# A change to a kernel

A Trainium2 kernel in Tile. Each change is traced through the code before it is run; then its result is given, and at the end why.

## The inputs

From the reference program:

~~~python
D_MODEL = 1024
BATCH = 1
SEQ = 512
DEPTH = 2
D_SSD = D_MODEL
SSD_HEADDIM = 64
SSD_HEADS = D_SSD // SSD_HEADDIM
SSD_GROUPS = 4
SSD_HPG = SSD_HEADS // SSD_GROUPS
D_STATE = 128
SSD_CONV = 4
CHUNK = 128
D_FOX = D_MODEL
FOX_HEADDIM = 64
FOX_HEADS = D_FOX // FOX_HEADDIM
Q_BLOCK = 128
D_MIX = D_SSD + D_FOX
EVEN_SIZES = (D_MIX, D_SSD + 2 * SSD_GROUPS * D_STATE, SSD_HEADS, D_FOX, D_FOX, D_FOX, FOX_HEADS)
EVEN_IN = D_MIX + D_SSD + 2 * SSD_GROUPS * D_STATE + SSD_HEADS + 3 * D_FOX + FOX_HEADS
D_CONV = 2 * D_MODEL
CONV_WIDTH = 31
ODD_IN = 3 * D_CONV
N_EVEN = (DEPTH + 1) // 2
N_ODD = DEPTH // 2
EPS = 1e-6
kernel_name = "hybrid_ssd_fox_conformer_trunk"
_drawn_inputs = setup_inputs
def setup_inputs(seed: int = 0) -> dict:
    key = jax.random.key(seed)
    ks = jax.random.split(key, 20)
    f32 = jnp.float32
    def nrm(k, shape, scale):
        return jax.random.normal(k, shape, f32) * scale
    def gain(k, shape):
        return 1.0 + 0.02 * jax.random.normal(k, shape, f32)
    ne, no = N_EVEN, N_ODD
    x = jax.random.normal(ks[0], (BATCH, SEQ, D_MODEL), f32)
    dt0 = jnp.exp(jax.random.uniform(ks[5], (ne, SSD_HEADS), f32, minval=math.log(1e-3), maxval=math.log(1e-1)))
    e_dt_bias = dt0 + jnp.log(-jnp.expm1(-dt0))
    e_a_log = jnp.log(jax.random.uniform(ks[6], (ne, SSD_HEADS), f32, minval=1.0, maxval=16.0))
    return {
        "x": x,
        "e_norm_pre": gain(ks[1], (ne, D_MODEL)),
        "e_w_in": nrm(ks[2], (ne, D_MODEL, EVEN_IN), D_MODEL ** -0.5),
        "e_conv_w": nrm(ks[3], (ne, SSD_CONV, D_SSD + 2 * SSD_GROUPS * D_STATE), SSD_CONV ** -0.5),
        "e_conv_b": nrm(ks[4], (ne, D_SSD + 2 * SSD_GROUPS * D_STATE), 0.02),
        "e_dt_bias": e_dt_bias,
        "e_a_log": e_a_log,
        "e_d_skip": 1.0 + 0.1 * jax.random.normal(ks[7], (ne, SSD_HEADS), f32),
        "e_fgate_b": jax.random.uniform(ks[8], (ne, FOX_HEADS), f32, minval=1.0, maxval=6.0),
        "e_ssd_norm": gain(ks[9], (ne, D_SSD)),
        "e_w_out": nrm(ks[10], (ne, D_MIX, D_MODEL), D_MIX ** -0.5),
        "e_norm_post": gain(ks[11], (ne, D_MODEL)),
        "o_norm_pre": gain(ks[12], (no, D_MODEL)),
        "o_w_in": nrm(ks[13], (no, D_MODEL, ODD_IN), D_MODEL ** -0.5),
        "o_conv_w": nrm(ks[14], (no, CONV_WIDTH, D_CONV), CONV_WIDTH ** -0.5),
        "o_conv_b": nrm(ks[15], (no, D_CONV), 0.02),
        "o_ln_g": gain(ks[16], (no, D_CONV)),
        "o_ln_b": nrm(ks[17], (no, D_CONV), 0.02),
        "o_w_out": nrm(ks[18], (no, D_CONV, D_MODEL), D_CONV ** -0.5),
        "o_norm_post": gain(ks[19], (no, D_MODEL)),
    }
def setup_inputs(seed=0):
    import zlib
    import numpy as np
    out = dict(_drawn_inputs(seed))
    spreads = {}
    factors = {'e_ssd_norm': 3.458,
     'e_norm_post': 3.323,
     'o_norm_pre': 3.273,
     'o_ln_g': 14.768,
     'o_ln_b': 14.382,
     'o_norm_post': 17.001,
     'o_conv_b': 6.22}
    for name, (base, spread) in spreads.items():
        noise = np.random.default_rng([zlib.crc32(name.encode()), seed]).standard_normal(out[name].shape)
        drawn = base * np.exp(spread * noise) if base else spread * noise
        out[name] = __import__('jax').numpy.asarray(drawn.astype(out[name].dtype))
    for name, factor in factors.items():
        out[name] = (out[name] * factor).astype(out[name].dtype)
    return out
~~~

## The kernel

This version passes the check below. Parts that the changes do not touch are left out, as marked.

~~~python
from contextlib import ExitStack
import concourse.bass as bass
import concourse.tile as tile
from concourse import mybir
from concourse.masks import make_identity
from concourse._compat import with_exitstack
F32 = mybir.dt.float32
F32R = mybir.dt.float32r
BF16 = mybir.dt.bfloat16
AF = mybir.ActivationFunctionType
ALU = mybir.AluOpType
AX = mybir.AxisListType
P = 128
S = 512
D = 1024
NB = S // P
KT = D // P
EPS = 1e-6
NEG = -1e30
C_Z = 0
C_ZF = 1024
C_XS = 2048
C_B = 3072
C_C = 3584
C_DT = 4096
C_Q = 4112
C_K = 5136
C_V = 6160
C_F = 7184
# ... lines 30 to 36 left out
):
    nc = tc.nc
    V, G, A, T = nc.vector, nc.gpsimd, nc.scalar, nc.tensor
    x, out = x[0], out[0]
    e_w_in, e_w_out, o_w_in, o_w_out = e_w_in[0], e_w_out[0], o_w_in[0], o_w_out[0]
    cp = ctx.enter_context(tc.tile_pool(name="const", bufs=1))
    rp = ctx.enter_context(tc.tile_pool(name="raw", bufs=3))
    ep = ctx.enter_context(tc.tile_pool(name="early", bufs=3))
    eh = ctx.enter_context(tc.tile_pool(name="earlyh", bufs=1))
    qp = ctx.enter_context(tc.tile_pool(name="q", bufs=7))
    tp = ctx.enter_context(tc.tile_pool(name="t", bufs=54))
    hp = ctx.enter_context(tc.tile_pool(name="spill", bufs=8, space=bass.MemoryType.DRAM))
    lop = ctx.enter_context(tc.tile_pool(name="los", bufs=64, space=bass.MemoryType.DRAM))
    sp = ctx.enter_context(tc.tile_pool(name="small", bufs=8))
    pp = ctx.enter_context(tc.tile_pool(name="psum", bufs=8, space=bass.MemoryType.PSUM))
    ctx.enter_context(tc.manual_schedule(engines={mybir.EngineType.PE}))
    HP = 601
    LA = 6
    LB = 5
    LC = 3
    NZ = [1,2]
    GLO = [3, 11]
    uid = [0]
    def nm(s):
        uid[0] += 1
        return f"{s}_{uid[0]}"
    def t2(s, dt=F32):
        return tp.tile([P, S], dt, tag="t", name=nm(s))
    def q8(s, shape, dt=F32R):
        return qp.tile([P] + shape, dt, tag="q", name=nm(s))
    def bank(s):
        return pp.tile([P, S], F32, tag="b", name=nm(s))
    def col(s, n=1, dt=F32, parts=P):
        return sp.tile([parts, n], dt, tag=f"c{n}", name=nm(s))
    def f32(t):
        return t.bitcast(F32)
    last_table = [None]
    def act(*a, **kw):
        if last_table[0] is None:
            i = A.activation(*a, **kw)
        else:
            with tc.issue_after(last_table[0]):
                i = A.activation(*a, **kw)
        last_table[0] = i.ins
        return i
    now = [0.0]
    def mm(o, l, r, start, stop):
        T.matmul(o, l, r, start=start, stop=stop, skip_group_check=True)
        now[0] += max(o.shape[-1] / 2400 + 0.014, 0.11)
    def tr(o, i, e):
        T.transpose(o, i, e)
        now[0] += 0.09
    def mm3(o, lh, ll, rh, rl, start, stop):
        mm(o, lh, rh, start, False)
        mm(o, lh, rl, False, False)
        mm(o, ll, rh, False, stop)
    def tok(b):
        return slice(b * P, (b + 1) * P)
    def split(hi, lo, src, hi_eng, lo_eng):
        hi_eng(hi, src)
        lo_eng.tensor_tensor(lo, src, f32(hi), ALU.subtract)
    def hilo(src, n=S, eng=None, s="hl", cast=None):
        h, l = t2(s + "h", F32R)[:, :n], t2(s + "l", F32R)[:, :n]
        split(h, l, src, cast or A.copy, eng or V)
        return h, l
    def load2(src, eng):
        ts = [t2("x") for _ in range(2)]
        for i in range(2):
            eng.dma_start(ts[i], src[:, i * S : (i + 1) * S])
        return ts
    def spill(t, s):
        d = hp.tile([P, S], F32, tag="h", name=nm(s))
        nc.sync.dma_start(d, t)
        return d
    def unspill(d, s):
        t = t2(s)
        nc.sync.dma_start(t, d)
        return t
    last_load, last_cast = [None], [None]
    evacs, act_last = [], [None]
    def evacuated(i):
        evacs.append((state["run"], i.ins))
    def cast(hi, src):
        done = [i for n, i in evacs if n <= state["split"] - 3]
        if state["split"] >= JO1 and act_last[0] is not None:
            done = act_last
        if done:
            with tc.issue_after(done[-1]):
                last_cast[0] = A.copy(hi, src).ins
        else:
            last_cast[0] = A.copy(hi, src).ins
    def wload(w, r0, nk, c0, n):
        raw = rp.tile([P, 1024], F32, tag="wr", name=nm("wr"))
        last_load[0] = nc.sync.dma_start(raw[:, : nk * n].rearrange("p (k f) -> p k f", k=nk),
                                         w[r0 : r0 + nk * P, c0 : c0 + n].rearrange("(k p) f -> p k f", p=P)).ins
        return raw
    def wtiles(small):
        if small:
            return [[t2("ws", F32R) for _ in range(2)] for _ in range(2)]
        q = q8("w", [2, 1024])
        return [[q[:, 0, :]], [q[:, 1, :]]]
    def lo_load(hl, lo):
        n = 1024 // len(hl[1])
        for i, t in enumerate(hl[1]):
            nc.sync.dma_start(f32(t), lo[:, i * n : (i + 1) * n])
# ... lines 142 to 156 left out
    def lo_ahead(js):
        def load(j):
            w, r0, nk, c0, n = j.spec
            t = ep.tile([P, 1024], F32, tag="e", name=nm("pre"))
            with tc.issue_after(last_load[0]):
                nc.sync.dma_start(t.rearrange("p (k f) -> p k f", k=nk),
                                  w[r0 : r0 + nk * P, c0 : c0 + n].rearrange("(k p) f -> p k f", p=P))
            return t
        def sub(t):
            h = eh.tile([P, 1024], F32R, tag="eh", name=nm("prh"))
            for i in range(2):
                sl = slice(i * S, i * S + S)
                with tc.issue_after(last_cast[0]):
                    A.copy(h[:, sl], t[:, sl])
                V.tensor_tensor(t.bitcast(F32R)[:, sl], t[:, sl], f32(h)[:, sl], ALU.subtract)
        def store(j, t):
            j.lo = lop.tile([P, 1024], F32, tag="lo", name=nm("lo"))
            nc.sync.dma_start(j.lo, t)
# ... lines 175 to 188 left out
        def __init__(self, w, r0, nk, c0, n, run, eng=None):
            self.spec, self.run, self.make = (w, r0, nk, c0, n), run, None if w is not None else eng
            self.lo = None
            jobs.append(self)
            self.eng = eng or (V if len(jobs) % 2 else G)
            self.small = False
            if w is not None and eng is V and len(jobs) % 16 in GLO:
                self.eng = G
    def load_to(n):
        while state["loaded"] < min(n, len(jobs)):
            j = jobs[state["loaded"]]
            state["loaded"] += 1
            if j.make:
                continue
            j.raw = wload(*j.spec)
            if j.lo is not None:
                j.hl = wtiles(j.small)
                lo_load(j.hl, j.lo)
    def split_to(n):
        while state["split"] < min(n, len(jobs)):
            load_to(state["split"] + 1)
            j = jobs[state["split"]]
            with tc.high_priority(offset=100):
                j.w = j.make() if j.make else wsplit(j)
            state["split"] += 1
        load_to(n + 2)
    def chunks():
        i = state["run"]
        split_to(i + 1)
        first = True
        for _ in jobs[i].run(*jobs[i].w):
            if first:
                split_to(i + 1 + ahead.get(i, 2))
                first = False
            yield
        state["run"] = i + 1
    early = iter(())
    done = {}
    class Steps:
        def __init__(self):
            self.todo = []
            self.credit = 0.0
            self.until = 0
        def add(self, name, fn, *needs, pe=True):
            self.todo.append((name, fn, needs, pe))
        def at(self, s):
            if any(n not in done for n, _ in s[2]):
                return None
            return max([0.0] + [done[n] + d for n, d in s[2]])
        def go(self, s):
            self.todo.remove(s)
            s[1]()
            done[s[0]] = now[0]
        def step(self):
            while True:
                s = next((s for s in self.todo if self.at(s) is not None and self.at(s) <= now[0]), None)
                if s is None:
                    return False
                self.go(s)
                if s[3]:
                    return True
        def others(self):
            while True:
                s = next((s for s in self.todo if not s[3] and self.at(s) is not None and self.at(s) <= now[0]), None)
                if s is None:
                    return
                self.go(s)
        def chunk(self):
            self.others()
            left = 8 * (self.until - state["run"])
            self.credit += sum(s[3] for s in self.todo) / max(left, 8)
            while self.credit >= 1.0:
                self.credit = self.credit - 1.0 if self.step() else 0.99
                if self.credit == 0.99:
                    break
        def rest(self):
            while self.todo:
                if not self.step():
                    s = min((s for s in self.todo if self.at(s) is not None), key=self.at)
                    now[0] = max(now[0], self.at(s))
    def run(n, after=None):
        for _ in range(n):
            for c, _ in enumerate(chunks()):
                if after is not None:
                    after()
                i = state["run"]
                if 5 <= i < 13 or 26 <= i < J1 - 2:
                    if (8 * i + c) % (7 if i >= 26 else 8) == 0:
                        next(early, None)
    mark = {}
    def rstd_of(ss, n, pre=None):
        v = col("var", ss.shape[-1])
        if pre is None:
            V.tensor_scalar(v, ss, 1.0 / n, EPS, ALU.mult, ALU.add)
        else:
            V.scalar_tensor_tensor(v, ss, 1.0 / n, pre, ALU.mult, ALU.add)
        r = col("rstd", ss.shape[-1])
        mark["rstd"] = G.tensor_tensor(r, v, mhalf.to_broadcast([P, ss.shape[-1]]), ALU.pow).ins
        return r
    def sumsq(src, dst=None):
        ss = col("ss") if dst is None else dst
        n = src.shape[-1]
        junk = t2("junk") if n <= S else q8("junk", [D], F32)
        mark["sq"] = A.activation(junk[:, :n], src, AF.Square, accum_out=ss).ins
        return ss
    def part_var(ss, n):
        p = col("pre")
        V.tensor_scalar(p, ss, 1.0 / n, EPS, ALU.mult, ALU.add)
        return p
    def scaled(dst, xs):
        pre = part_var(sumsq(xs[0]), D)
        r = rstd_of(sumsq(xs[1]), D, pre)
        for t, u in zip(xs, dst):
            mark["scale"] = V.tensor_scalar(u, t, r, None, ALU.mult).ins
    def to_uT(uh, ul, half, us, g0, rows_first=False):
        def transposes(kp, b):
            for j in range(2):
                k = 2 * kp + j
                tr(pbs[kp][:, j * 256 + b * P : j * 256 + (b + 1) * P],
                   us[b][k // 4][:, k % 4 * P : (k % 4 + 1) * P], ident)
        pbs = {}
        if rows_first:
# ... lines 311 to 313 left out
        for kp in range(KT // 2):
# ... lines 315 to 327 left out
            for j in range(2):
                k = 2 * kp + j
                src = pb[:, j * 256 : (j + 1) * 256]
                g = g0[:, k : k + 1]
                V.scalar_tensor_tensor(ul[k][:, sl], src, g, f32(uh[k])[:, sl], ALU.mult, ALU.subtract)
    xq = [q8("x", [2, D], F32) for _ in range(2)]
    xb = [xq[b // 2][:, b % 2, :] for b in range(NB)]
    v1 = cp.tile([88, P], F32, name="v1")
    v2 = cp.tile([64, P], F32, name="v2")
    for i in range(2):
        nc.sync.dma_start(xb[0][:, i * S : (i + 1) * S], x[tok(0), i * S : (i + 1) * S])
    A.dma_start(v1[0:8, :], e_norm_pre[0].rearrange("(t p) -> t p", p=P))
    for i in range(2):
        nc.sync.dma_start(xb[1][:, i * S : (i + 1) * S], x[tok(1), i * S : (i + 1) * S])
    ident = cp.tile([P, P], F32, name="ident")
    make_identity(nc, ident)
    mhalf = cp.tile([P, 1], F32, name="mhalf")
    G.memset(mhalf, -0.5)
    A.activation(col("warm"), mhalf, AF.Square)
    ones = cp.tile([P, P], F32, name="ones")
    G.memset(ones, 1.0)
    mrow = t2("mrow")[:, :P]
    G.memset(mrow, 0.0)
    G.affine_select(out=mrow, in_=mrow, compare_op=ALU.is_ge, fill=NEG, base=0,
                    pattern=[[-1, P]], channel_multiplier=1)
    maskT = cp.tile([P, P], F32, name="maskT")
    G.memset(maskT, 0.0)
    G.affine_select(out=maskT, in_=maskT, compare_op=ALU.is_ge, fill=NEG, base=0,
                    pattern=[[1, P]], channel_multiplier=-1)
    identb = cp.tile([P, P], BF16, name="identb")
    V.tensor_copy(identb, ident)
    maskq = cp.tile([P, P], BF16, name="maskq")
    V.tensor_copy(maskq, mrow)
    raw = t2("wdt")
    G.memset(raw[:, : KT * 48], 0.0)
    keep, stk = t2("keep")[:48, :], t2("stk")
    G.memset(keep, 1.0)
    G.memset(keep[0:16, :].rearrange("p (c l) -> p c l", l=P)[:, :, 0:1], 0.0)
    G.memset(stk, 0.0)
    r3 = raw[:, : KT * 48].rearrange("p (k f) -> p k f", k=KT)
    c0 = cp.tile([P, 8], F32, name="c0")
    pb = bank("pv")
    tr(pb[:, :8], v1[0:8, :], ident[:8, :8])
    V.tensor_copy(c0, pb[:, :8])
    ROWS = [(e_conv_b[0], 16), (e_ssd_norm[0], 8), (o_norm_pre[0], 8),
            (o_conv_b[0], 16), (o_ln_g[0], 16), (o_ln_b[0], 16)]
    o_cb, o_gssd, o_gpre1, o_cb1, o_lng, o_lnb = 8, 24, 32, 40, 56, 72
    dsk = cp.tile([P, 16], F32, name="dsk")
    bcol = cp.tile([48, 1], F32, name="bcol")
    scol = cp.tile([48, 1], F32, name="scol")
    kcol = cp.tile([48, 1], F32, name="kcol")
    alog = cp.tile([16, 1], F32, name="alog")
    c1 = cp.tile([P, 88], F32, name="c1")
    c2 = cp.tile([P, 64], F32, name="c2")
    cw = cp.tile([P, 496], F32, name="cw")
    def load_columns():
# ... lines 384 to 386 left out
        G.memset(kcol, -1.0)
        nc.sync.dma_start(bcol[0:16, :], e_dt_bias[0].rearrange("(h o) -> h o", o=1))
        nc.sync.dma_start(bcol[32:48, :], e_fgate_b[0].rearrange("(h o) -> h o", o=1))
        nc.sync.dma_start(alog, e_a_log[0].rearrange("(h o) -> h o", o=1))
        nc.sync.dma_start(v2, e_conv_w[0].rearrange("k (t p) -> (k t) p", p=P))
        at = 8
        for src, n in ROWS:
            nc.sync.dma_start(v1[at : at + n, :], src.rearrange("(t p) -> t p", p=P))
            at += n
        nc.sync.dma_start(dsk, e_d_skip[0].partition_broadcast(P))
    def columns():
        pb = bank("pv")
        tr(pb[:, :88], v1, ident[:88, :88])
        tr(pb[:, 128:192], v2, ident[:64, :64])
        V.tensor_copy(c1, pb[:, :88])
        V.tensor_copy(c2, pb[:, 128:192])
    cvc = {}
    def conv_columns_load():
        v3 = cvc["v"] = t2("v3")
        nc.sync.dma_start(v3[:124, :].rearrange("p (a c) -> p a c", a=4),
                          o_conv_w[0].rearrange("k (t c) -> (k t) c", c=P).rearrange("(a p) c -> p a c", p=124))
    def conv_columns():
        v3 = cvc["v"]
        pb = bank("cw")
        for a in range(4):
            tr(pb[:, a * 124 : (a + 1) * 124], v3[:124, a * P : (a + 1) * P], ident[:124, :124])
        V.tensor_copy(cw, pb[:, :496])
        bm = col("bm")
        V.tensor_reduce(bm, c1[:, o_cb1 : o_cb1 + 16], AX.X, ALU.add)
        pb = bank("bm")
        mm(pb[:, 0:1], ones, bm, True, True)
        bs = col("bs")
        V.tensor_scalar(bs, pb[:, 0:1], -1.0 / 2048, None, ALU.mult)
# ... lines 420 to 422 left out
    def fm_chunks(pb, m, wh, wl, uh, ul, sl=slice(0, S)):
        for k in range(KT):
            mm3(pb[:m, sl], wh(k), wl(k), uh[k][:, sl], ul[k][:, sl], k == 0, k == KT - 1)
            yield
    def fm_job(w, c0, evac, uh, ul, eng=None):
        def go(wh, wl):
            pb = bank("m")
            yield from fm_chunks(pb, P, wh, wl, uh, ul)
            evac(pb)
        return Job(w, 0, KT, c0, P, go, eng)
    bcx, zs, yT, oT, vv, qk = {}, {}, {}, {}, {}, {}
    def conv4(pb, ti):
        acc = t2("cv")
        w = [c2[:, k * 16 + ti : k * 16 + ti + 1] for k in range(4)]
        with tc.high_priority(offset=HP):
            A.activation(acc, pb, AF.Identity, bias=c1[:, o_cb + ti : o_cb + ti + 1], scale=w[3])
            for s in range(1, 4):
                V.scalar_tensor_tensor(acc[:, s:], pb[:, : S - s], w[3 - s], acc[:, s:], ALU.mult, ALU.add)
        return acc
    BASE = {"B": (C_B, 8), "C": (C_C, 12), "x": (C_XS, 0)}
    def xbc(kind, i):
        base, t0 = BASE[kind]
        def evac(pb):
            bcx[kind, i] = conv4(pb, t0 + i)
            done[kind, i] = now[0]
        return fm_job(e_w_in, base + i * P, evac, uh, ul)
    def z_ssd(ch):
        pbs = []
        def go(k2, wh, wl):
            if k2 == 0:
                pbs.extend(bank("tm") for _ in range(NB))
            for b in range(NB):
                for j in range(2):
                    k = 2 * k2 + j
                    mm(pbs[b], uh[k][:, tok(b)], wh(j), k == 0, False)
                    mm(pbs[b], uh[k][:, tok(b)], wl(j), False, False)
                    mm(pbs[b], ul[k][:, tok(b)], wh(j), False, k == KT - 1)
                    if k == KT - 1:
                        if b == 0:
                            zs[ch] = q8("zs", [NB, S], F32)
                        A.copy(zs[ch][:, b, :], pbs[b])
                        if b == NB - 1:
                            done["z", ch] = now[0]
# ... lines 466 to 468 left out
    def v_proj(ch):
        pbs = []
        def go(k4, wh, wl):
            if k4 == 0:
                pbs.extend(bank("tm") for _ in range(2))
            for b2 in range(2):
              for j in range(4):
                k = 4 * k4 + j
                for b in (2 * b2, 2 * b2 + 1):
                    o = pbs[b // 2][:, b % 2 * 256 : b % 2 * 256 + 256]
                    mm(o, uh[k][:, tok(b)], wh(j), k == 0 and b % 2 == 0, False)
                    mm(o, uh[k][:, tok(b)], wl(j), False, False)
                    mm(o, ul[k][:, tok(b)], wh(j), False, k == KT - 1)
                    if b % 2 == 1:
                        if k == KT - 1:
# ... lines 484 to 495 left out
    def z_fox(j):
        def evac(pb):
            oT[j] = t2("zf")
            A.copy(oT[j], pb)
            done["zf", j] = now[0]
        fm_job(e_w_in, C_ZF + j * P, evac, uh, ul)
    def qk_proj(j):
        def evac_q(pq):
            for s in range(2):
                h = 2 * j + s
                src = slice(64 * s, 64 * s + 64)
                QS, QX = t2("QS", F32R), t2("QX", F32R)
                A.mul(QS[0:64, :], pq[src, :], 0.125)
                V.scalar_tensor_tensor(QS[64:128, :], pq[src, :], 0.125, f32(QS)[0:64, :], ALU.mult, ALU.subtract)
                V.tensor_copy(QX[0:64, :], f32(QS)[0:64, :])
                G.memset(f32(QX)[64:68, :], 1.0)
                nc.sync.dma_start(f32(QX)[66:68, :], f32(chl)[32 + h : 33 + h, :, :])
                qk["q", h] = (QS, QX)
                done["q", h] = now[0]
        def evac_k(pk):
            for s in range(2):
                h = 2 * j + s
                src = slice(64 * s, 64 * s + 64)
                KS, KX = t2("KS", F32R), t2("KX", F32R)
                A.copy(KS[0:64, :], pk[src, :])
                V.tensor_tensor(KX[0:64, :], pk[src, :], f32(KS)[0:64, :], ALU.subtract)
                V.tensor_copy(KS[64:128, :], f32(KS)[0:64, :])
                G.memset(f32(KX)[64:68, :], 1.0)
                nc.sync.dma_start(f32(KX)[64:66, :], f32(chl)[64 + h : 65 + h, :, :])
                qk["k", h] = (KS, KX)
                done["k", h] = now[0]
        fm_job(e_w_in, C_Q + j * P, evac_q, uh, ul)
        fm_job(e_w_in, C_K + j * P, evac_k, uh, ul)
    RES = 10
# ... lines 530 to 533 left out
        def need(i, k):
            fn = stages[i][0]
            while at[i] < min(k + 1, nk):
                r = fn(at[i])
                if i == len(stages) - 1:
                    hl[at[i]] = r
                at[i] += 1
        def lead_in():
            most = max(lead for _, lead in stages)
            for k in range(most):
                for i, (_, lead) in enumerate(stages):
                    need(i, k + lead - most)
        def step(pb, b, k, wh, wl):
            h, l = hl[k]
            mm(pb, h[:, tok(b)], wh, k == 0, False)
            mm(pb, h[:, tok(b)], wl, False, False)
            mm(pb, l[:, tok(b)], wh, False, k == nk - 1)
# ... lines 551 to 597 left out
        def finish(b):
            ss = sumsq(pb1[b])
            r = rstd_of(ss, D, s0[b])
            y1 = [o0[b], t2("y1")]
            V.tensor_tensor(y1[1], pb1[b], gpost[1], ALU.mult)
            for f in range(2):
                V.scalar_tensor_tensor(y1[f], y1[f], r, xr[b][f], ALU.mult, ALU.add)
            done(b, y1)
# ... lines 606 to 632 left out
    def resid0(b):
        return load2(x[tok(b), :], nc.sync)
    def done0(b, y1):
        x1.append([spill(t, "x1") for t in y1])
        u = [t2("u") for _ in range(2)]
        scaled(u, y1)
        us1.append(u)
    def start1():
        for k in range(KT):
            uh1[k], ul1[k] = t2("uh1", F32R), t2("ul1", F32R)
        to_uT(uh1, ul1, 0, us1[0:2], c1[:, o_gpre1 : o_gpre1 + 8])
    JO = len(jobs)
# ... lines 645 to 647 left out
    NT = 16
    acc, hs, part, pv, sz = {}, {}, {}, {}, {}
    sums = []
    NPS = [0] * 8
    NPT = [10] * 7 + [9]
    NPE = [0] * 7 + [4]
    PACE_DVE = 1.03
    PACE_POOL = 0.45
    LEAD = 8
    MAN1 = False
    NSMALL = 4
    ENG1 = V
    def val_job(j):
        def evac(pb):
            pv[j] = pb
        fm_job(o_w_in, j * P, evac, uh1, ul1, ENG1)
    def gate_job(j):
        def evac(pb):
            glu(j, pv.pop(j), pb)
        fm_job(o_w_in, 2048 + j * P, evac, uh1, ul1, ENG1)
    def glu(j, pv, pg):
        with tc.high_priority(offset=HP):
            sg = t2("sg")
            evacuated(act(sg, pg, AF.Sigmoid))
        def product():
            hs[j] = t2("h1")
            V.tensor_tensor(hs[j], pv, sg, ALU.mult)
            hs["t", j] = clock[0]
# ... lines 676 to 683 left out
    HALVES = ((0, 256), (256, S))
    def glu_half(j, half, pv, pg):
        sl = slice(*HALVES[half])
        if half == 0:
            hs["sg", j] = t2("sg")
            hs["h", j] = t2("h1")
        sg, h = hs["sg", j], hs["h", j]
        act(sg[:, sl], pg[:, sl], AF.Sigmoid)
        V.tensor_tensor(h[:, sl], pv[:, sl], sg[:, sl], ALU.mult)
        hs["at", j, half] = clock[0]
        if half == 1:
            hs[j] = h
    def z_job(j):
        def evac(pb):
            if j >= 8:
                sz[j] = t2("sz")
            else:
                if j % 4 == 0:
                    sz["q"] = q8("sz", [4, S], F32)
                sz[j] = sz["q"][:, j % 4, :]
            evacuated(act(sz[j], pb, AF.Silu) if NT - 1 in hs else A.copy(sz[j], pb))
        fm_job(o_w_in, 4096 + j * P, evac, uh1, ul1, ENG1)
    def w31(k, j):
        return cw[:, k * 16 + j : k * 16 + j + 1]
    clock = [0]
    later = []
    def defer(n, fn):
        later.append((clock[0] + n, fn))
    def tap_job(j):
        n = NPE[j // 2]
        def diagonals():
            ts = []
            for i in range(n):
                if i % 4 == 0:
                    ts.append(t2("dg"))
                A.activation(ts[-1][:, tok(i % 4)], ident, AF.Copy, scale=w31(29 - i, j))
            return [ts]
        def go(ts):
            a = pacc[j] = bank("acc")
            for i in range(n):
                s = i + 1
                mm(a[:, s:], ts[i // 4][:, tok(i % 4)], hs[j][:, : S - s], i == 0, i == n - 1)
                yield
            pacc["t", j] = clock[0]
# ... lines 728 to 732 left out
        def prod(i):
            if i < n * len(js):
                j, s = js[i % len(js)], s0 + i // len(js)
                prs[i] = t2("prod")
                A.activation(prs[i][:, s:], hs[j][:, : S - s], AF.Copy, scale=w31(30 - s, j))
# ... lines 738 to 770 left out
                def prod(i):
                    if i < n:
                        s = 1 + i
                        c = max(lo, s)
                        prs[i] = t2("prod")
                        A.activation(prs[i][:, c:hi], h[:, c - s : hi - s], AF.Copy, scale=w31(30 - s, j))
# ... lines 777 to 790 left out
    def pool_stream():
        yield from pool_halves((0, 1))
        for j in range(2, NT):
            while j not in hs or clock[0] < hs["t", j] + (3 if j > 1 else 0):
                yield
            yield from pool_adds((j,), 1 + NPE[j // 2], NPT[j // 2] - 1, False)
    def take(j):
        while not part.get(j) or clock[0] < part[j][0][1] + 4:
            yield False
        return part[j].pop(0)[0]
# ... lines 801 to 864 left out
    def tap():
        for _ in range(2):
            turn[0] ^= 1
            if next(lanes[turn[0]], False):
                return True
        return False
    credit = [0.0, 0.0]
    def tick():
        clock[0] += 1
        while later and later[0][0] <= clock[0]:
            later.pop(0)[1]()
        credit[0] += PACE_DVE
        credit[1] += PACE_POOL
        while credit[0] >= 1:
            credit[0] = credit[0] - 1 if tap() else 0
        while credit[1] >= 1:
            credit[1] -= 1
            next(pool, None)
# ... lines 883 to 897 left out
    st = {}
    def stats1():
        pb = bank("st")
        for i in range(2):
            for b in range(NB):
                mm(pb[:, 4 * i + b : 4 * i + b + 1], tot[i][:, tok(b)], ones[:, 0:1], True, True)
        mq = st["mq"] = col("mq", 8)
        V.tensor_scalar(mq, pb[:, :8], 1.0 / 2048, None, ALU.mult)
        va = col("va", 4)
        V.tensor_tensor(va, mq[:, :4], mq[:, :4], ALU.mult)
        V.tensor_tensor(va, mq[:, 4:8], va, ALU.subtract)
        V.tensor_scalar(va, va, 0.0, EPS, ALU.max, ALU.add)
        rs = st["r"] = col("rstd4", 4)
        G.tensor_tensor(rs, va, mhalf.to_broadcast([P, 4]), ALU.pow)
        for i, c in enumerate((mq, rs)):
            dm = st["d", i] = t2("dm")
            for b in range(NB):
                V.tensor_scalar(dm[:, tok(b)], ident, c[:, b : b + 1], None, ALU.mult)
    def stats2():
        for i, n in enumerate(("mu", "rs")):
            st[n] = bank(n)
            for b in range(NB):
                mm(st[n][:, tok(b)], ones, st["d", i][:, tok(b)], True, True)
    act1 = {}
    def lnorm(j):
        t = acc.pop(j)
        V.tensor_tensor(t, t, st["mu"], ALU.subtract)
        V.tensor_tensor(t, t, st["rs"], ALU.mult)
        act1[j] = t2("s")
        act(act1[j], t, AF.Silu, bias=c1[:, o_lnb + j : o_lnb + j + 1], scale=c1[:, o_lng + j : o_lng + j + 1])
    def lgate(j):
        G.tensor_tensor(act1[j], act1[j], sz[j], ALU.mult)
    def lparts(j):
        def high(h, src):
            act_last[0] = A.copy(h, src).ins
        return hilo(act1.pop(j), cast=high)
    def done1(b, y1):
        for f in range(2):
            nc.sync.dma_start(out[tok(b), f * S : (f + 1) * S], y1[f])
    out_proj(o_w_out, [(lnorm, LA), (lgate, LB), (lparts, LC)],
             NT, gpost1, lambda b: [unspill(d, "x1") for d in x1[b]], done1, {})
# ... lines 939 to 943 left out
    load_to(1)
    nc.sync.dma_start(r3[:, :, 0:16], e_w_in[:, C_DT : C_DT + 16].rearrange("(k p) f -> p k f", p=P))
    nc.sync.dma_start(r3[:, :, 32:48], e_w_in[:, C_F : C_F + 16].rearrange("(k p) f -> p k f", p=P))
    for b in range(2):
        scaled(us[b], us[b])
    for b in range(2, 4):
        nc.sync.dma_start(xb[b], x[tok(b), :])
        if b == 2:
            load_to(2)
    load_columns()
    jobs[0].eng, jobs[1].eng = V, V
    with tc.issue_after(mark["sq"]), tc.issue_after(mark["rstd"]), tc.issue_after(mark["scale"]):
        split_to(1)
    to_uT(uh, ul, 0, us[0:2], c0, True)
    split(dh, dl, raw[:, : KT * 48], A.copy, V)
    for b in range(2, 4):
        scaled(us[b], us[b])
        with tc.issue_after(mark["sq"]):
            split_to(b)
    ws = [wdt] + [jobs[i].w for i in range(3)]
    def together(js, half):
        gens = [fm_chunks(first[i], P if i else 48, *ws[i], uh, ul, slice(half * 256, half * 256 + 256)) for i in js]
        for _ in zip(*gens):
            pass
        for g in gens:
            for _ in g:
                pass
# ... lines 971 to 982 left out
    def row(s, dt=F32):
        return t2(s, dt)[:48, :]
    with tc.high_priority(offset=HP):
# ... lines 986 to 989 left out
        e = row("e")
        act(e, ab, AF.Exp, scale=-1.0)
        acol = cp.tile([16, 1], F32, name="acol")
        act(acol, alog, AF.Exp)
        V.tensor_scalar(kcol[0:16, :], acol, -1.0, None, ALU.mult)
        u1 = row("u1")
        V.tensor_scalar(u1, e, 1.0, None, ALU.add)
        ln = row("ln")
        act(ln, u1, AF.Ln)
        ru = row("ru")
        act(ru, ln, AF.Exp, scale=-1.0)
        d1 = row("d1")
        V.tensor_scalar(d1, u1, 1.0, None, ALU.subtract)
        V.tensor_tensor(d1, e, d1, ALU.subtract)
        V.tensor_tensor(d1, d1, ru, ALU.mult)
        V.tensor_tensor(ln, ln, d1, ALU.add)
        spl = row("spl")
        V.scalar_tensor_tensor(spl, v, 0.0, ln, ALU.max, ALU.add)
        lnd = row("lnd")
        V.tensor_scalar(lnd[0:16, :], spl[0:16, :], 1e-37, None, ALU.max)
        act(lnd[0:16, :], lnd[0:16, :], AF.Ln)
        da = row("da")
        V.tensor_scalar(da, spl, kcol, None, ALU.mult)
        cs = row("cs")
        V.tensor_tensor_scan(cs, keep, da, 0.0, ALU.mult, ALU.add)
        V.tensor_tensor(stk[32:48, :], lnd[0:16, :], cs[0:16, :], ALU.subtract)
        ee = row("ee")
        for c in range(NB):
            act(ee[0:16, tok(c)], cs[0:16, tok(c)], AF.Exp, bias=cs[0:16, (c + 1) * P - 1 : (c + 1) * P], scale=-1.0)
        V.tensor_tensor(stk[0:16, :], spl[0:16, :], ee[0:16, :], ALU.mult)
        act(stk[96:112, :], cs[0:16, :], AF.Exp)
    chl = cp.tile([80, 2, S], F32R, name="chl")
    csh, csl = chl[:, 0, :], chl[:, 1, :]
    A.copy(csh[0:48, :], cs)
    V.tensor_tensor(csl[0:48, :], cs, f32(csh)[0:48, :], ALU.subtract)
    V.tensor_scalar(chl[64:80], f32(chl)[32:48], -1.0, None, ALU.mult)
    cs2 = cp.tile([P, S], F32R, name="cs2")
    sel2 = cp.tile([P, 16], F32R, name="sel2")
    G.memset(f32(cs2), 0.0)
    V.tensor_copy(cs2[0:16, :], f32(csh)[0:16, :])
    V.tensor_copy(cs2[32:48, :], f32(csl)[0:16, :])
    V.tensor_tensor(sel2, ident[:, 0:16], ident[:, 32:48], ALU.add)
    tk = cp.tile([P, NB, P], F32, name="tk")
    cdec = cp.tile([P, 16, NB], F32, name="cdec")
    dg = sp.tile([16, 16, NB], F32, tag="dg", name="dg", bufs=1)
    cse = cs[0:16, :].rearrange("p (c l) -> p c l", l=P)[:, :, P - 1]
    V.tensor_tensor(dg, ident[0:16, 0:16].unsqueeze(2).to_broadcast([16, 16, NB]),
                    cse.unsqueeze(1).to_broadcast([16, 16, NB]), ALU.mult)
    for i, (kind, k) in enumerate((("B", 0), ("C", 0), ("x", 0))):
        bcx[kind, k] = conv4(first[1 + i], BASE[kind][1] + k)
        done[kind, k] = now[0]
    done["dt"] = now[0]
    def decay_chain():
        pb = bank("tk")
        for c in range(NB):
            tr(pb[:, tok(c)], stk[:, tok(c)], ident)
        V.tensor_copy(tk, pb.rearrange("p (c f) -> p c f", c=NB))
        pb = bank("cd")
        mm(pb[:, :64], ones[0:16, :], dg.rearrange("p h c -> p (h c)"), True, True)
        act(cdec.rearrange("p h c -> p (h c)"), pb[:, :64], AF.Exp)
    def v4(t):
        return t.rearrange("p (c h d) -> p c h d", c=2, h=4)
    def h4(t):
        return t.rearrange("p (h d) -> p h d", h=4)
    def q256(t, c):
        return t[c // 2][:, c % 2 * 256 : c % 2 * 256 + 256]
    SG = {}
    DL = [2, 7, 4, 11, 4, 9, 4, 9, 9, 3, 3, 9]
    def silus(g):
        st = SG[g] = {}
        Bf, Cf = bcx.pop(("B", g)), bcx.pop(("C", g))
        st["x"] = [bcx.pop(("x", 2 * g + i)) for i in range(2)]
        for t in (Bf, Cf, *st["x"]):
            act(t, t, AF.Silu)
        if g < 2:
            act(zs[g], zs[g], AF.Silu)
        st["Bf"], st["Cf"] = Bf, Cf
    def bc_parts(g):
        st = SG[g]
        eng = G if g else V
        st["B"] = hilo(st["Bf"], eng=eng)
        st["C"] = hilo(st.pop("Cf"), eng=eng)
    def x_tokens(g, i):
        def hb(q, c0):
            ap = tk[:, c0 : c0 + 2, q * 32 + 4 * g : q * 32 + 4 * g + 4]
            return ap.unsqueeze(3).to_broadcast([P, 2, 4, 64])
        st = SG[g]
        st["hb"] = hb
        pb = bank("xt")
        for j in range(2):
            for f in range(2):
                tr(pb[:, j * 256 + f * P : j * 256 + (f + 1) * P], st["x"][f][:, tok(2 * i + j)], ident)
        with tc.high_priority(offset=HP):
            st.setdefault("xd", []).append(hilo(pb))
            a = t2("xe")
            V.tensor_tensor(v4(a), v4(pb), hb(0, 2 * i), ALU.mult)
            y = t2("y")
            db = dsk[:, 4 * g : 4 * g + 4].unsqueeze(1).unsqueeze(3).to_broadcast([P, 2, 4, 64])
            V.tensor_tensor(v4(y), v4(pb), db, ALU.mult)
        st.setdefault("xe", []).append(a)
        st.setdefault("y", []).append(y)
        if i == 1:
            del st["x"]
    def xe_parts(g, i):
        xe = SG[g]["xe"]
        xe[i] = hilo(xe[i], eng=G)
    def b_tokens(g):
        Bf = SG[g].pop("Bf")
        pb = bank("Bt")
        for c in range(3):
            tr(pb[:, tok(c)], Bf[:, tok(c)], ident)
        with tc.high_priority(offset=HP):
            SG[g]["Bt"] = hilo(pb[:, :384], 384)
    def cbT(g):
        st = SG[g]
        cb = bank("cb")
        for c in range(NB):
            mm3(cb[:, tok(c)], st["B"][0][:, tok(c)], st["B"][1][:, tok(c)], st["C"][0][:, tok(c)], st["C"][1][:, tok(c)], True, True)
        st["cb"] = t2("cbs")
        with tc.high_priority(offset=HP):
            A.copy(st["cb"], cb)
    def states(g):
        S_ = SG[g]
        st = [bank("st") for _ in range(2)]
        Bth, Btl = S_["Bt"]
        for c in range(3):
            eh, el = [q256([p[i] for p in S_["xe"]], c) for i in range(2)]
            mm3(q256(st, c), Bth[:, tok(c)], Btl[:, tok(c)], eh, el, True, True)
        with tc.high_priority(offset=HP):
            H = S_["H"] = [t2("H") for _ in range(2)]
            for c in range(3):
                h = q256(H, c)
                if c == 0:
                    A.copy(h, q256(st, 0))
                else:
                    dec = cdec[:, 4 * g : 4 * g + 4, c].unsqueeze(2).to_broadcast([P, 4, 64])
                    V.tensor_tensor(h4(h), h4(q256(H, c - 1)), dec, ALU.mult)
                    V.tensor_tensor(h, h, q256(st, c), ALU.add)
    def state_parts(g):
        H = SG[g]["H"]
        r = []
        with tc.high_priority(offset=HP):
            for i, w in enumerate((512, 256)):
                r.append(hilo(H[i][:, :w], w))
        SG[g]["H"] = [p[0] for p in r], [p[1] for p in r]
    def yoff(g):
        st = SG[g]
        y = st["y"]
        Ch, Cl = st["C"]
        HH, HL = st.pop("H")
        yo = [bank("yo") for _ in range(2)]
        for c in range(1, NB):
            mm3(q256(yo, c), Ch[:, tok(c)], Cl[:, tok(c)], q256(HH, c - 1), q256(HL, c - 1), True, True)
        t = t2("yo")
        eb = tk[:, 1, 96 + 4 * g : 96 + 4 * g + 4].unsqueeze(2).to_broadcast([P, 4, 64])
        V.tensor_tensor(h4(t[:, 256:]), h4(yo[0][:, 256:]), eb, ALU.mult)
        V.tensor_tensor(y[0][:, 256:], y[0][:, 256:], t[:, 256:], ALU.add)
        t = t2("yo")
        V.tensor_tensor(v4(t), v4(yo[1]), st["hb"](3, 2), ALU.mult)
        V.tensor_tensor(y[1], y[1], t, ALU.add)
    ms = {}
    def seg(h):
        bc = bank("bc")
        mm(bc, sel2[:, h : h + 1].to_broadcast([P, P]), cs2, True, True)
        s = t2("seg")
        for c in range(NB):
          with tc.high_priority(offset=HP):
            V.scalar_tensor_tensor(s[:, tok(c)], bc[:, tok(c)], tk[:, c, 32 + h : 33 + h], maskT, ALU.add, ALU.add)
        act(s, s, AF.Exp)
        ms[h] = s
    def mprod(h):
        s = ms[h]
        V.tensor_tensor(s, s, SG[h // 4]["cb"], ALU.mult)
        ms[h] = hilo(s)
    def ydiag(h):
        st = SG[h // 4]
        hh = h % 4
        if hh == 0:
            st["yd"] = [bank("yd") for _ in range(2)]
        mh, ml = ms.pop(h)
        for c in range(NB):
            o = q256(st["yd"], c)[:, hh * 64 : hh * 64 + 64]
            xh, xl = [q256([p[i] for p in st["xd"]], c)[:, hh * 64 : hh * 64 + 64] for i in range(2)]
            mm3(o, mh[:, tok(c)], ml[:, tok(c)], xh, xl, True, True)
    def gate(g):
        with tc.high_priority(offset=HP):
            st = SG[g]
            y, yd = st["y"], st["yd"]
            for i in range(2):
                V.tensor_tensor(y[i], y[i], yd[i], ALU.add)
                ys = y[i].rearrange("p (c f) -> p c f", c=2)
                V.tensor_tensor(ys, ys, zs[g // 2][:, 2 * i : 2 * i + 2, g % 2 * 256 : g % 2 * 256 + 256], ALU.mult)
    def gate_sums(g):
        with tc.high_priority(offset=HP):
            y = SG[g]["y"]
            ss = col("ss", 4)
            for c in range(NB):
                sumsq(q256(y, c), ss[:, c : c + 1])
            SG[g]["r"] = rstd_of(ss, 256)
    def gate_scale(g):
        with tc.high_priority(offset=HP):
            y, r = SG[g]["y"], SG[g]["r"]
            for c in range(NB):
                V.tensor_scalar(q256(y, c), q256(y, c), r[:, c : c + 1], None, ALU.mult)
    def to_yT(g, f):
        y = SG[g]["y"]
        pb = bank("yT")
        for c in range(NB):
            tr(pb[:, tok(c)], q256(y, c)[:, f * P : (f + 1) * P], ident)
        k = 2 * g + f
        yT[k] = t2("yT")
        with tc.high_priority(offset=HP):
          A.activation(yT[k], pb, AF.Copy, scale=c1[:, o_gssd + k : o_gssd + k + 1])
        if f == 1:
            del SG[g]
    def fox_silus(a):
        for j in range(4 * a, 4 * a + 4):
            act(oT[j], oT[j], AF.Silu)
    def ssd(steps):
        add = steps.add
        add("tk", decay_chain, ("dt", 24))
        for g in range(4):
            need = [(("B", g), 1), (("C", g), 1), (("x", 2 * g), 1), (("x", 2 * g + 1), 1)]
# ... lines 1213 to 1216 left out
            for i in range(2):
                add(("xt", g, i), lambda g=g, i=i: x_tokens(g, i), *([(("xt", g, 0), 0)] if i else [(("silu", g), DL[1]), ("tk", 3)]))
                add(("xep", g, i), lambda g=g, i=i: xe_parts(g, i), (("xt", g, i), DL[2]), pe=False)
            add(("Bt", g), lambda g=g: b_tokens(g), (("silu", g), DL[1]))
            add(("cb", g), lambda g=g: cbT(g), (("bcp", g), DL[3]))
            for h in range(4 * g, 4 * g + 4):
                need = [(("cb", g), 1)]
                if h > 3:
                    need.append((("yd", h - 4), 0))
# ... lines 1226 to 1243 left out
    def attention(steps):
        pr, ph, pl = {}, {}, {}
        osum = [None]
        def sa(h, i):
            QS, QX = qk["q", h]
            KS, KX = qk["k", h]
            L = P * (i + 1)
            qs = tok(i)
            ps = bank("s")
            mm(ps[:, :L], QS[:, qs], KS[:, :L], True, False)
            mm(ps[:, :L], QX[0:68, qs], KX[0:68, :L], False, False)
            mm(ps[:, L - P : L], identb, maskq, False, True)
            with tc.high_priority(offset=HP):
                nmx = col("nmx")
                V.tensor_reduce(nmx, ps[:, :L], AX.X, ALU.max, negate=True)
                p = pr[h, i] = t2("pr")
                rs = col("rs")
                act(p[:, :L], ps[:, :L], AF.Exp, bias=nmx, accum_out=rs)
                ri = col("ri")
                V.reciprocal(ri, rs)
# ... lines 1264 to 1266 left out
        def sb(h, i):
            if i == 0:
                ph[h], pl[h] = q8("ph", [NB, S]), q8("pl", [NB, S])
            p = pr.pop((h, i))
            pb = bank("pT")
            for kb in range(i + 1):
                tr(pb[:, tok(kb)], p[:, tok(kb)], ident)
            src = pb.rearrange("p (k q) -> p k q", k=NB)[:, : i + 1, :]
            with tc.high_priority(offset=HP):
                split(ph[h][:, : i + 1, tok(i)], pl[h][:, : i + 1, tok(i)], src, A.copy, V)
        def sc(h):
            po = bank("o")
            hh, hl = ph.pop(h), pl.pop(h)
            for kb in range(NB):
                v = vv[h // 4, kb // 2][kb % 2][:, h % 4 * P : h % 4 * P + P]
                d = slice(kb * P, S)
                mm(po[:, d], v, hh[:, kb, d], kb == 0, False)
                mm(po[0:64, d], v[:, :64], hl[:, kb, d], False, kb == NB - 1)
            if h % 2 == 0:
                osum[0] = t2("os")
            rows = slice(64 * (h % 2), 64 * (h % 2) + 64)
            A.copy(osum[0][rows, :], po[64:128, :])
            V.tensor_tensor(osum[0][rows, :], osum[0][rows, :], po[0:64, :], ALU.add)
            if h % 2:
                V.tensor_tensor(oT[h // 2], oT[h // 2], osum[0], ALU.mult)
        add = steps.add
# ... lines 1293 to 1365 left out
_INS = ["x", "e_norm_pre", "e_w_in", "e_conv_w", "e_conv_b", "e_dt_bias", "e_a_log", "e_d_skip", "e_fgate_b",
        "e_ssd_norm", "e_w_out", "e_norm_post", "o_norm_pre", "o_w_in", "o_conv_w", "o_conv_b", "o_ln_g",
        "o_ln_b", "o_w_out", "o_norm_post"]
_OUTS = [((1, 512, 1024), "float32")]
def kernel(**inputs):
# ... lines 1371 to 1377 left out
    for name in _INS:
        a = _np.ascontiguousarray(inputs[name])
        arrays[f"in_{name}_dram"] = a
        args.append(nc.dram_tensor(f"in_{name}_dram", a.shape, _mybir.dt.from_np(a.dtype), kind="ExternalInput").ap())
    for i, (shape, dtype) in enumerate(_OUTS):
        dt = _mybir.dt.from_np(_np.dtype(dtype))
        args.append(nc.dram_tensor(f"out_{i}_dram", shape, dt, kind="ExternalOutput").ap())
# ... lines 1385 to 1390 left out
~~~

## The check

Each version is built for the chip and then run in the instruction-level simulator with its race detector on. The run must end, and the outputs must be finite and agree with the reference within bounds. A version can fail by a data race, a semaphore race, a deadlock, NaN or inf, wrong values, a read of memory that it has not written, or a refusal by the build. The simulator fills memory that was never written with NaN and refuses most reads of bytes that still belong to an earlier tile. Tile gives a tile its slot at its first write; tiles of one tag take their slots in the order in which the code first writes them, while other ready work may be reordered; a deadlock over slots is found when the kernel is built. The race detector takes semaphore waits and drains, with what follows from them, as order. Queue order serves between TensorE's matmuls and transposes, except in the row-tile case below; on another engine it does not order a compute instruction's write after an earlier compute instruction's read, whatever the distance. It also counts as data races, when nothing orders them, two engines on one PSUM bank and 32-partition quadrant, reads included; two matmuls from different row tiles of one tiling mode into one bank and quadrant; and two Pool instructions in which different Q7 cores both read or both write the same 16 partitions, the cores being counted from each operand's start partition. A wait on an engine's compute instruction covers its earlier compute instructions. Most reads of SBUF or PSUM bytes last written under another tensor's name are refused, padding included.

## Change 1, to the kernel above

~~~diff
--- before.py
+++ after.py
@@ -351,8 +351,8 @@
     G.affine_select(out=mrow, in_=mrow, compare_op=ALU.is_ge, fill=NEG, base=0,
                     pattern=[[-1, P]], channel_multiplier=1)
     maskT = cp.tile([P, P], F32, name="maskT")
-    G.memset(maskT, 0.0)
-    G.affine_select(out=maskT, in_=maskT, compare_op=ALU.is_ge, fill=NEG, base=0,
+    G.memset(maskT, 1.0)
+    G.affine_select(out=maskT, in_=maskT, compare_op=ALU.is_ge, fill=0.0, base=0,
                     pattern=[[1, P]], channel_multiplier=-1)
     identb = cp.tile([P, P], BF16, name="identb")
     V.tensor_copy(identb, ident)
@@ -1018,16 +1018,20 @@
             act(ee[0:16, tok(c)], cs[0:16, tok(c)], AF.Exp, bias=cs[0:16, (c + 1) * P - 1 : (c + 1) * P], scale=-1.0)
         V.tensor_tensor(stk[0:16, :], spl[0:16, :], ee[0:16, :], ALU.mult)
         act(stk[96:112, :], cs[0:16, :], AF.Exp)
-    chl = cp.tile([80, 2, S], F32R, name="chl")
+    chl = cp.tile([112, 2, S], F32R, name="chl")
     csh, csl = chl[:, 0, :], chl[:, 1, :]
     A.copy(csh[0:48, :], cs)
     V.tensor_tensor(csl[0:48, :], cs, f32(csh)[0:48, :], ALU.subtract)
     V.tensor_scalar(chl[64:80], f32(chl)[32:48], -1.0, None, ALU.mult)
+    A.copy(csh[96:112, :], stk[32:48, :])
+    V.tensor_tensor(csl[96:112, :], stk[32:48, :], f32(csh)[96:112, :], ALU.subtract)
     cs2 = cp.tile([P, S], F32R, name="cs2")
     sel2 = cp.tile([P, 16], F32R, name="sel2")
     G.memset(f32(cs2), 0.0)
     V.tensor_copy(cs2[0:16, :], f32(csh)[0:16, :])
     V.tensor_copy(cs2[32:48, :], f32(csl)[0:16, :])
+    i4 = [ident[64:72, 64 + 4 * i : 68 + 4 * i].unsqueeze(2).to_broadcast([8, 4, P]) for i in range(2)]
+    V.tensor_tensor(cs2[64:72, :].rearrange("p (c l) -> p c l", c=4), i4[0], i4[1], ALU.add)
     V.tensor_tensor(sel2, ident[:, 0:16], ident[:, 32:48], ALU.add)
     tk = cp.tile([P, NB, P], F32, name="tk")
     cdec = cp.tile([P, 16, NB], F32, name="cdec")
@@ -1069,6 +1073,12 @@
         eng = G if g else V
         st["B"] = hilo(st["Bf"], eng=eng)
         st["C"] = hilo(st.pop("Cf"), eng=eng)
+        sel = st["sel"] = t2("sel", F32R)
+        G.memset(f32(sel), 0.0)
+        A.copy(h4(sel[:48, :]), f32(sel2)[:48, 4 * g : 4 * g + 4].unsqueeze(2).to_broadcast([48, 4, P]))
+        for h in range(4):
+            r = 96 + 4 * g + h
+            nc.sync.dma_start(f32(sel)[64:72, h * P : h * P + P], f32(chl)[r : r + 1, :, :])
     def x_tokens(g, i):
         def hb(q, c0):
             ap = tk[:, c0 : c0 + 2, q * 32 + 4 * g : q * 32 + 4 * g + 4]
@@ -1107,7 +1117,8 @@
             mm3(cb[:, tok(c)], st["B"][0][:, tok(c)], st["B"][1][:, tok(c)], st["C"][0][:, tok(c)], st["C"][1][:, tok(c)], True, True)
         st["cb"] = t2("cbs")
         with tc.high_priority(offset=HP):
-            A.copy(st["cb"], cb)
+            V.tensor_tensor(st["cb"].rearrange("p (c l) -> p c l", c=4), cb.rearrange("p (c l) -> p c l", c=4),
+                            maskT.unsqueeze(1).to_broadcast([P, 4, P]), ALU.mult)
     def states(g):
         S_ = SG[g]
         st = [bank("st") for _ in range(2)]
@@ -1150,11 +1161,10 @@
     ms = {}
     def seg(h):
         bc = bank("bc")
-        mm(bc, sel2[:, h : h + 1].to_broadcast([P, P]), cs2, True, True)
+        mm(bc, SG[h // 4]["sel"][:, h % 4 * P : h % 4 * P + P], cs2, True, True)
         s = t2("seg")
-        for c in range(NB):
-          with tc.high_priority(offset=HP):
-            V.scalar_tensor_tensor(s[:, tok(c)], bc[:, tok(c)], tk[:, c, 32 + h : 33 + h], maskT, ALU.add, ALU.add)
+        with tc.high_priority(offset=HP):
+            V.tensor_scalar(s, bc, 88.0, None, ALU.min)
         act(s, s, AF.Exp)
         ms[h] = s
     def mprod(h):
~~~

### Trace

1. The hunks in order.
   - `maskT` becomes a 1/0 mask; it was 0/NEG. It is [128,128] in the const pool, written by G.
   - `chl` grows from 80 to 112 partitions. Rows 96:112 receive a high and a low part of `stk[32:48, :]`, one write on A and one on V.
   - `cs2` rows 64:72 receive `i4[0] + i4[1]`, on V.
   - `bc_parts` takes a new tag-"t" tile `sel`, written by a G memset, an A copy and four DMAs from `chl`.
   - `cbT` evacuates its bank with a V multiply by `maskT`; it was an A copy.
   - `seg` uses `sel` as the stationary operand, and one V min with 88 replaces four V operations that read `tk` and `maskT`.

2. `maskT`. `G.memset(maskT, 1.0)` is followed by affine_select with pattern [[1,P]] and channel_multiplier -1. The value is l - p, and the input is kept where it is at least 0. Row 0 is all ones, row 64 is ones from column 64, and row 127 has only column 127. Could another printed reader still want the additive mask? The only printed reader was the removed `seg` line. In `cb`, the partition is the B token and the column is the C token, so ones for l >= p is the causal side. The orientation matches the use.

3. `chl` size. The bytes per partition are 2*512*4 = 4096, before and after, since partitions cost nothing in the free dimension. Rows 48:64 and 80:96 are never written. Are they read? Printed readers take rows within 0:48 (32+h, 32..47, among them), 64+h (64..79), and now 96+4g+h (96..111). For g=0,h=0 that is 96, for g=2,h=1 it is 105, and for g=3,h=3 it is 111. All are written rows.

4. `A.copy(csh[96:112, :], stk[32:48, :])`. It has one SBUF input at partition 32 and its output at 96, 16 rows each. The source was written under that name by `V.tensor_tensor(stk[32:48, :], lnd[0:16, :], cs[0:16, :], ALU.subtract)`. Output and input quadrants differ, which the neighbouring `act(stk[96:112, :], cs[0:16, :], AF.Exp)` also has. ScalarE takes one tensor input here, and the stated pair rule concerns two SBUF inputs of a Vector operation, so it does not reach this copy.

5. `V.tensor_tensor(csl[96:112, :], stk[32:48, :], f32(csh)[96:112, :], ALU.subtract)`. Where do the two inputs start?
   - in0 is `stk`, allocated by `t2("stk")` in SBUF, starting at partition 32, quadrant 1.
   - in1 is `chl[:, 0, :]` rows 96:112, allocated by `cp.tile` in SBUF, starting at partition 96, quadrant 3.
   - Neither is PSUM and neither is a pointer scalar.
   The Trainium skill, under "Two Vector instructions with no wait between them", states that the compiler back end compares the start partitions of the SBUF inputs of `tensor_tensor` and refuses the instruction with NCC_IBIR297 when they differ. Here 32 differs from 96.

6. Is the comparison escaped somehow, for example by a view that shifts the start? `f32` is only a bitcast, and `csh` is a slice over dimension 1 of `chl`, so the partition start stays 96. `stk` is a full [P,S] tile sliced at 32, and no line rebases it. The engine is written explicitly as V, so nothing reassigns it. A wait cannot help either: waits concern the hang that such an instruction may cause with a later one, while the refusal looks at the operands alone.

7. Do unchanged two-input lines show the same pattern, which would speak against this reading?
   - `V.tensor_tensor(csl[0:48, :], cs, f32(csh)[0:48, :], ...)` starts at 0 and 0.
   - The `stk[0:16]` write reads `spl[0:16]` and `ee[0:16]`, both 0.
   - The `QS[64:128]` line reads `pq[src, :]` and `QS[0:64]`, but `pq` is a PSUM bank.
   - `osum[0][rows, :]` plus `po[0:64, :]` has `po` in PSUM.
   No printed unchanged pair has both inputs in SBUF at different starts, so the new line stands alone.

8. `cs2[64:72]`. `i4[0]` is ident[64:72, 64:68] and `i4[1]` is ident[64:72, 68:72], both starting at partition 64. Row 64+k holds 1 in chunk c when k = c or k = c+4. For k=0 that is chunk 0, for k=3 chunk 3, and for k=7 chunk 3. Each view becomes [8,4,128], matching the rearranged output. The memset of `cs2` precedes it on G, and Tile orders that write pair.

9. `sel`. The memset fills all 128 rows. The A copy writes rows 0:48 as [48,4,128] from four columns of `sel2`, which hold 1 at rows head and 32+head. The DMA source is one row of 2*512 = 1024 values and the destination is 8*128 = 1024. In flattened order row 64+k gets part k//4, chunk k%4. Both sides are F32 views, so no cast arises. Whether the builder pairs shapes [1,2,512] and [8,128] is not shown, so this is a residual doubt, not a finding.

10. Arithmetic of `seg`. bc[m, (c,l)] = cs high + cs low at (c,l), plus the high and low parts of (ln dt - cs) at (c,m). That equals the old exponent without the mask. On the non-causal side it may grow large; min with 88 gives exp near 1.65e38, below the fp32 limit of about 3.4e38. `mprod` then multiplies by a `cb` entry that is exactly 0, giving 0. On the causal side the exponent stays small, so the clamp does not act. No infinity or wrong value appears.

11. `cbT`. One input is in PSUM and the other is the `maskT` broadcast in SBUF, so only one tensor comes from PSUM, which is allowed. The output is an SBUF tile. Tile orders the V read behind the matmuls.

12. Slots. `sel` holds one more of the 54 "t" slots per group, from `bc_parts` until the last `seg`. The `ssd` scheduling lines are partly left out, so the live total cannot be formed. `SG[h // 4]["sel"]` exists when `seg` runs only if `bc_parts` came first; the printed needs give ("cb", g) after ("bcp", g), and the `seg` registration itself is left out.

13. Weighing. The mask, selector and clamp algebra hold. The fault met first is the subtraction of step 5, certain on every schedule because it depends only on operand starts 32 and 96, and met in the build before any simulation. Slot pressure and the reshaped DMA are only possible faults. The forecast is a refusal by the build.

Verdict before the run: the build refuses it (chance of passing: 9 in 100).

### Result

The version passed the check.

## Why change 1 passed

A near version produced NaN or inf:

~~~text
NonfiniteError: dt.float32@bc_166_993_set:[[512, 128], [1, 512]]_acted has 1508 nonfinite elements, 2.301025390625%
~~~

From that version to this one:

~~~diff
--- before.py
+++ after.py
@@ -1165,9 +1165,10 @@
         s = t2("seg")
         with tc.high_priority(offset=HP):
-            act(s, bc, AF.Exp)
+            V.tensor_scalar(s, bc, 88.0, None, ALU.min)
+        act(s, s, AF.Exp)
         ms[h] = s
     def mprod(h):
         s = ms[h]
-        V.scalar_tensor_tensor(s, s, 3e38, SG[h // 4]["cb"], ALU.min, ALU.mult)
+        V.tensor_tensor(s, s, SG[h // 4]["cb"], ALU.mult)
         ms[h] = hilo(s)
     def ydiag(h):
~~~

The easiest place to break is the exponential in `seg`. The mask is no longer added before it, so `bc` holds unmasked exponents, and on the non-causal side they can be large and positive. `V.tensor_scalar(s, bc, 88.0, None, ALU.min)` caps them before `act(s, s, AF.Exp)`. exp(88) is about 1.65e38, below the fp32 limit of about 3.4e38. `cbT` has already multiplied `cb` by the 1/0 `maskT`, so `mprod` forms finite times 0, which is 0.

The near version ran `act(s, bc, AF.Exp)` first and applied `3e38` with `ALU.min` afterwards. Its message reports 1508 nonfinite elements in the activated `bc`. That is 1508 of 128 * 512 = 65536, the printed 2.301 percent. The later minimum could have bounded an infinity, but the check objects at the activation's result. The deciding rule comes from the message, and the bound from fp32 arithmetic.

The subtraction reading `stk[32:48, :]` and `f32(csh)[96:112, :]` also built and ran. The Trainium skill (VectorE, "Two Vector instructions with no wait between them") says the compiler back end refuses such a pair, so the build of this check did not apply that refusal. The pass in the simulator does not settle how the pair behaves on a chip, which was not tried. Tile orders later Vector instructions that could hang with such a pair.

The trace in hindsight. Step 5 went wrong. It found the starts correctly, 32 and 96, in `V.tensor_tensor(csl[96:112, :], stk[32:48, :], f32(csh)[96:112, :], ALU.subtract)`, but assumed that the back end's NCC_IBIR297 refusal is part of this check's build. Nothing printed shows that.

Step 6 dismissed waits as irrelevant. Yet Tile is described as making later Vector instructions wait for one whose two SBUF inputs start in different quadrants. That treats the form as buildable, and should have lowered the certainty before the run. Step 7 found no other such pair in the printed code, but that shows only that the form is new, not that it is refused. Step 13 then called the refusal certain on every schedule, which is false.

Step 10 was sound: the clamp at 88, the finite exponential and the exact zero in `cb` are the reasons the values hold. It should have been ranked as the riskiest place.

To carry over. When an additive mask before an exponential becomes a multiplicative mask after it, check that the unmasked exponent is bounded before the activation. Before forecasting a refusal from two SBUF inputs in different quadrants, check whether the build in use applies that rule or only orders the instructions after it.
